# A change to a kernel

A Trainium2 kernel in raw Bass. Each change is traced through the code before it is run; then its result is given, and at the end why.

## The inputs

From the reference program:

~~~python
D_MODEL = 1024
BATCH = 1
SEQ = 512
DEPTH = 2
N_MIXERS = 2
HEAD_DIM = 64
N_HEADS = D_MODEL // HEAD_DIM
ATTN_WIDTH = N_HEADS * HEAD_DIM
ROPE_THETA = 10000.0
NORM_EPS = 1e-6
NSA_KV_HEADS = 2
NSA_GROUP = N_HEADS // NSA_KV_HEADS
NSA_KV_WIDTH = NSA_KV_HEADS * HEAD_DIM
NSA_BRANCHES = 3
CMP_LEN = 32
CMP_STRIDE = 16
CMP_HIDDEN = 256
SLC_LEN = 64
SLC_TOP = 16
WIN_LEN = 512
NSA_IN = ATTN_WIDTH + 6 * NSA_KV_WIDTH + ATTN_WIDTH + NSA_BRANCHES * N_HEADS
SLC_Q_BLOCK = 32
WIN_Q_BLOCK = 128
DIL_PATTERNS = ((128, 1), (512, 4), (2048, 16))
DIL_GROUP_HEADS = (N_HEADS - 2 * (N_HEADS // 3), N_HEADS // 3, N_HEADS // 3)
DIL_IN = 4 * ATTN_WIDTH
DIL_Q_BLOCK = 32
DEPTH_2 = 1
N_Q_HEADS = 8
N_KV_HEADS = 2
Q_PER_KV = N_Q_HEADS // N_KV_HEADS
ATTN_WIDTH_2 = N_Q_HEADS * HEAD_DIM
KV_WIDTH = N_KV_HEADS * HEAD_DIM
WINDOW = 128
ATTN_BLOCK = WINDOW
CONV_WIDTH = D_MODEL - ATTN_WIDTH_2
CONV_K = 3
IN_PROJ_WIDTH = ATTN_WIDTH_2 + 2 * KV_WIDTH + 3 * CONV_WIDTH
def setup_inputs(seed=0):
    out = dict(first_inputs(seed))
    for name, value in second_inputs(seed + 1).items():
        if name != "x":
            out[name + "_2"] = value
    return out
def setup_inputs(seed=0):
    import zlib
    import numpy as np
    out = dict(_drawn_inputs(seed))
    spreads = {}
    factors = {'norm_g': 5.637,
     'ada_b': 4.553,
     'nsa_pe_k': 8.0,
     'nsa_pe_v': 8.0,
     'nsa_ck_w1': 4.466,
     'nsa_ck_w2': 4.407,
     'norm1_g_2': 7.341,
     'q_norm_g_2': 8.0,
     'k_norm_g_2': 8.0,
     'sinks_2': 8.0,
     'attn_out_g_2': 8.0,
     'conv_out_g_2': 8.0,
     'norm2_g_2': 8.0,
     'peer_wq_2': 3.939,
     'peer_subkeys_2': 3.993,
     'peer_u_2': 4.387,
     'peer_v_2': 3.937}
    for name, (base, spread) in spreads.items():
        noise = np.random.default_rng([zlib.crc32(name.encode()), seed]).standard_normal(out[name].shape)
        drawn = base * np.exp(spread * noise) if base else spread * noise
        out[name] = jnp.asarray(drawn.astype(out[name].dtype))
    for name, factor in factors.items():
        out[name] = (out[name] * factor).astype(out[name].dtype)
    return out
~~~

## The kernel

This version passes the check below. Parts that the changes do not touch are left out, as marked.

~~~python
import math
from contextlib import ExitStack
import numpy as np
import concourse.bass as bass
from concourse import mybir
F32 = mybir.dt.float32
F32R = mybir.dt.float32r
U32 = mybir.dt.uint32
I32 = mybir.dt.int32
ALU = mybir.AluOpType
ACT = mybir.ActivationFunctionType
AX = mybir.AxisListType
# ... lines 13 to 16 left out
KD = D // P
DH = 64
# ... lines 19 to 29 left out
R = 4
RS = 3
PIECE = KD * P
# ... lines 33 to 39 left out
def offsets(widths):
    at, out = 0, {}
    for name, w in widths.items():
        out[name] = (at, at + w)
        at += w
# ... lines 45 to 57 stand in the diff
        def sb(name, shape, dt=F32):
            return ctx.enter_context(nc.sbuf_tensor(name, shape, dt))
        def sem(name):
            return ctx.enter_context(nc.semaphore(name))
        ps = ctx.enter_context(nc.psum_tensor("ps", [P, 8, 512], F32))
# ... lines 63 to 66 left out
        mod = sb("mod", [P, 96])
        amp = sb("amp", [P, 4, KD])
        csil = sb("csil", [P, 2, KD])
# ... lines 70 to 72 left out
        HR_AT, WR_AT = ARENA, ARENA + 2 * KD * T
# ... lines 74 to 77 left out
        def place(name, at, shape, dt=F32):
# ... lines 79 to 88 left out
        def S(name):
            a, b = SMALL_AT[name]
            return sml[:, a:b]
        def area(at, *shape):
            n = math.prod(shape)
            assert at + n <= ARENA, (at, shape)
            v = arena[:, at:at + n]
            if len(shape) == 2:
                v = v.rearrange("p (a b) -> p a b", b=shape[1])
            elif len(shape) == 3:
                v = v.rearrange("p (a b c) -> p a b c", b=shape[1], c=shape[2])
            return v
# ... lines 101 to 103 left out
        piece_in = [sem(f"piece_in{i}") for i in range(R)]
        piece_used = sem("piece_used")
# ... lines 106 to 114 left out
        class Work:
            asked = 0
            used = 0
# ... lines 118 to 133 stand in the diff
        def used_of(n):
            return n - sum(a < n for a in ada_list)
        def ask_pieces(sp, upto):
            while Work.asked < min(upto, N_PIECES):
                n = Work.asked
                if n >= R:
                    m = n - R
                    if m in split_of:
                        sp.wait_ge(lo_done, split_of[m] + 1)
                    elif m in ada_place:
                        sp.wait_ge(ada_used, ada_place[m] + 1)
                    else:
                        sp.wait_ge(piece_used, used_of(m + 1))
                sp.dma_start(ring[:, n % R, :], w_stream[n]).then_inc(piece_in[n % R], 16)
                Work.asked += 1
        def split_hi(act, n):
            i = split_of[n]
            assert i == Work.hi
            Work.hi += 1
            act.wait_ge(piece_in[n % R], 16 * (n // R + 1))
            if i >= RS:
                act.wait_ge(piece_used, used_of(split_list[i - RS] + 1))
            act.activation(w_split[:, i % RS, 0, :], ring[:, n % R, :], ACT.Copy).then_inc(hi_done, 1)
        def split_lo(pool, n):
            i = split_of[n]
            assert i == Work.lo
            Work.lo += 1
            pool.wait_ge(hi_done, i + 1)
# ... lines 162 to 167 stand in the diff
                pe.wait_ge(lo_done, split_of[n] + 1)
                return w_split[:, split_of[n] % RS, :, :]
            pe.wait_ge(piece_in[n % R], 16 * (n // R + 1))
            return ring[:, n % R, :]
        HI_LO = ((0, 0), (0, 1), (1, 0))
        def feature_unit(pe, n, bank, src, src_ready=None):
            w = piece_ready(pe, n)
            for k in range(KD):
                if src_ready:
                    src_ready.wait(pe, k + 1)
                for a, b in HI_LO:
# ... lines 179 to 200 stand in the diff
                        bank_free(pe, i)
                    for a, b in HI_LO:
                        mm = pe.matmul(ps[:, bank + i, 0:cols], src[b][:, k, tokens(i)], w[:, a, at:at + cols],
# ... lines 204 to 216 stand in the diff
                dve.scalar_tensor_tensor(out=total, in0=ring[:, piece % R, :], scalar=c, in1=total,
                                         op0=ALU.mult, op1=ALU.add).then_inc(ada_used, 1)
# ... lines 219 to 228 stand in the diff
        def class_tokens(r):
            return slice(r, T, TT)
        def phase():
            return nc.Block()
        class Since:
            def __init__(self, sem, base):
                self.sem, self.base = sem, base
            def wait(self, eng, n):
                eng.wait_ge(self.sem, self.base + n)
# ... lines 238 to 242 left out
        def norm_parts(tag, src, dst, sq, units, bank, amps, shifts, parts=None):
# ... lines 244 to 247 left out
            upper, done = since("norm_hi", units if parts else 0), since("norm_done", units if parts else 0)
            def dve_squares(dve):
                for k in range(0, units, 2):
                    dve.tensor_tensor(sq[:, k, :], src[:, k, :], src[:, k, :], ALU.mult).then_inc(sq_d.sem, 1)
            def act_squares(act):
                for k in range(1, units, 2):
                    act.activation(sq[:, k, :], src[:, k, :], ACT.Square).then_inc(sq_a.sem, 1)
# ... lines 255 to 315 left out
        class ColumnNorm:
# ... lines 317 to 353 left out
            def pe_sums(self, pe):
# ... lines 355 to 359 left out
                for s in range(self.sets):
                    self.squared.wait(pe, (KD - 1) * self.sets + s + 1)
                    for i in range(TT):
                        at = (2 + s) * TT + i
# ... lines 364 to 369 left out
            def pe_sums_stored(self, pe):
                self.squared.wait(pe, KD)
                for i in range(TT):
                    for k in range(KD):
                        at = i if k < KD - 1 else 2 * TT + i
# ... lines 375 to 382 left out
            def dve_chain(self, dve):
                def cols(t, s):
# ... lines 385 to 398 left out
                if self.sets == 2:
                    first = ps[:, 7, 5 * TT:6 * TT]
# ... lines 401 to 419 left out
            def dve_scale(self, dve):
                self.spread.wait(dve, 1)
                for k in range(KD + 1):
# ... lines 423 to 426 left out
                    if k >= 1:
                        self.upper.wait(dve, k)
                        dve.scalar_tensor_tensor(out=h_lo[:, k - 1, :], in0=ntmp[:, k - 1, :],
                                                 scalar=self.shifts[:, k - 1:k], in1=h_hi[:, k - 1, :].bitcast(F32),
                                                 op0=ALU.add, op1=ALU.subtract).then_inc(self.done.sem, 1)
# ... lines 432 to 442 left out
        n0 = ColumnNorm(0, amp[:, 0, :], mod[:, 0:8], (5,), stored=True)
# ... lines 444 to 450 left out
        turns = area(9216, 2, T)
# ... lines 452 to 458 stand in the diff
                sp.dma_start(sml[:, :], small_dram).then_inc(small_in, 16)
                sp.dma_start(pos_i, pos_in.partition_broadcast(P)).then_inc(pos_loaded, 16)
                ask_pieces(sp, R)
# ... lines 462 to 470 stand in the diff
                for i, name in enumerate(("c", "c2")):
                    act.activation(csil[:, i, :], S(name), ACT.Silu).then_inc(silu_done, 1)
                act.wait_ge(x_loaded, 32)
                n0.act_squares_stored(act)
# ... lines 475 to 487 stand in the diff
                n0.pe_sums_stored(pe)
                ada_chunk(pe, 0, ada_sum0, 6)
                n0.pe_spread(pe)
                ada_chunk(pe, 1, ada_sum0, 6)
            @block.vector
            def _(dve):
# ... lines 494 to 499 left out
                for i, quarter in enumerate((0.25, 0.0)):
# ... lines 501 to 516 left out
                    dve.tensor_scalar(wrap[:, i, :], wrap[:, i, :], -3.1415925, None,
# ... lines 518 to 533 stand in the diff
            def pe_part(pe, r):
# ... lines 535 to 552 left out
        def evacuated(order, sems):
            def wait(eng, i):
                eng.wait_ge(sems[order[i]], sum(o == order[i] for o in order[:i + 1]))
            return wait
        rp = area(0, 10, T)
        qr = area(5120, 10, T)
# ... lines 559 to 575 left out
        rope_nsa = rope_parts("r0", 10, lambda r: rp[:, r, :], rt1, rt2, lambda r: qr[:, r, :],
# ... lines 577 to 594 stand in the diff
                    if u >= 4:
                        rope_nsa[0](pe, u - 4)
                for kv, pe_name in enumerate(("pek", "pev")):
# ... lines 598 to 604 stand in the diff
                                o = ps[:, 6 + ch, kv * 64:kv * 64 + 2 * N_CMP].rearrange("p (g n) -> p g n", g=2)
                                wt = w[:, m * CMP_H + ch * P:m * CMP_H + (ch + 1) * P]
                                pe.matmul(o, wt, xc[:, kv, :, tap:tap + 8 * (N_CMP - 1) + 1:8],
                                          start=(tap == 0), stop=False)
                                mm = pe.matmul(o, wt, S(pe_name)[:, tap:tap + 1].unsqueeze(2).to_broadcast([P, 2, N_CMP]),
                                               start=False, stop=(tap == 15))
# ... lines 611 to 619 stand in the diff
                                  h1[:, 0, ch, g * N_CMP:(g + 1) * N_CMP], start=(ch == 0), stop=(ch == 1))
# ... lines 621 to 625 left out
                for u in range(15, 23):
                    if u < 17:
                        rope_nsa[4].wait(pe, u - 6)
                    elif u < 21:
# ... lines 630 to 636 stand in the diff
                    n = 14 if 12 <= u < 15 else u
                    act.wait_ge(piece_used, used_of(piece_of(n) + 1))
# ... lines 639 to 647 left out
                split_hi(act, piece_of(2))
                n0.act_upper(act)
                for u in range(1, 12):
# ... lines 651 to 657 stand in the diff
                    split_hi(act, piece_of(u))
# ... lines 659 to 663 left out
            def _(pool):
                parted = [piece_of(u) for u in range(2, 23)]
# ... lines 666 to 679 stand in the diff
                            ins = dve.tensor_copy(xc[par * DH:(par + 1) * DH, kv, g, :], pair[:, :, par])
                            if g * 2 + par < 3:
                                note("dve", ins)
# ... lines 683 to 690 stand in the diff
                    rows = slice(g * DH, (g + 1) * DH)
                    dve.tensor_copy(kcm[rows, g, 0:N_CMP], ps[rows, 6, 128:128 + N_CMP])
# ... lines 693 to 698 stand in the diff
        cmx = area(WORK + 1536, NH)
# ... lines 700 to 703 left out
        with phase() as block:
# ... lines 705 to 724 left out
            def _(act):
                for i in range(TT):
# ... lines 727 to 734 left out
                    act.activation(ptc, ps[:, 4, :], ACT.Copy).then_inc(c_copied, 1)
# ... lines 736 to 770 left out
        def attention(tag, block, units, work, finish, finish_pool=None, pe_filler=None, dve_filler=None, ask=0,
# ... lines 772 to 775 left out
            SB, PB, TB = 3, 4, 3
# ... lines 777 to 790 left out
            def copy(n, eng):
# ... lines 792 to 795 left out
                src, dst = ps[:, 3 + n % 2, 0:nb * P], prt[:, n % TB, 0:nb * P]
# ... lines 797 to 889 left out
        ks_pad = place("ks_pad", WR_AT + 4 * T, [2, 2, T])
# ... lines 891 to 912 left out
        def nsa_finish_pool(pool, o_read):
            for g in range(16):
# ... lines 915 to 917 left out
                    pool.wait_ge(added, g - 7)
# ... lines 919 to 941 stand in the diff
            @block.sync
            def _(sp):
                ask_pieces(sp, at + KD + R)
# ... lines 945 to 951 stand in the diff
                norm.pe_sums(pe)
            @block.vector
            def _(dve):
                dve_before(dve)
                for u in range(KD):
                    dve.wait_ge(piece_used, used_of(at + u + 1))
                    dve.scalar_tensor_tensor(out=xT[:, u, :], in0=ps[:, 4 + u % 3, :],
                                             scalar=gate_cols[:, u:u + 1], in1=xT[:, u, :],
                                             op0=ALU.mult, op1=ALU.add).then_inc(added_x.sem, 1)
                    norm.dve_total(dve, u)
            @block.scalar
            def _(act):
                for u in range(split_before, 3):
                    split_hi(act, at + u)
                act_before(act)
                norm.root_table(act)
                for u in range(KD):
                    if u + 3 < KD:
                        split_hi(act, at + u + 3)
                    norm.act_square(act, u, added_x)
            @block.gpsimd
            def _(pool):
                for u in range(split_before, 3):
                    split_lo(pool, at + u)
                if pool_before:
                    pool_before(pool)
                for u in range(3, KD):
                    split_lo(pool, at + u)
        def transposes(pe, src, units, read, done):
            for u in range(units):
# ... lines 982 to 985 left out
                mm.then_inc(done, 1)
        e_t, e_z, e_mod = sem("e_transposed"), sem("e_gated"), sem("e_mod")
        e_hi, e_lo = sem("e_hi"), sem("e_lo")
        with phase() as block:
            def dve5(dve):
                for u in range(KD + 2):
# ... lines 992 to 994 left out
                    if u >= 2:
                        k = u - 2
# ... lines 997 to 1005 stand in the diff
                dve.tensor_tensor(amp[:, 2, :], amp[:, 2, :], S("fg"), ALU.mult)
            n1 = ColumnNorm(0, amp[:, 1, :], mod[:, 24:32], (6,))
            def act5(act):
# ... lines 1009 to 1015 stand in the diff
# ... lines 1016 to 1023 left out
# ... lines 1024 to 1030 stand in the diff
        quarter, member = orders[:, 2 * P:2 * P + TT], orders[:, 2 * P + TT:2 * P + 2 * TT]
        share = orders[:, 2 * P + 2 * TT:]
        with phase() as block:
# ... lines 1034 to 1049 stand in the diff
                        v = u - 17
# ... lines 1051 to 1071 stand in the diff
                            rope_dil[3].wait(act, u - 3)
                        ins = act.activation(raw6[:, u % 4, :], b, ACT.Copy)
                    elif u < 24:
# ... lines 1075 to 1079 left out
                        else:
                            ins = act.activation(vt6[:, v % 2, :].rearrange("p (r a) -> p r a", r=TT),
                                                 b.rearrange("p (a r) -> p r a", r=TT), ACT.Copy)
# ... lines 1083 to 1104 stand in the diff
            for h in range(NH):
                u, keys = h // 2, kd_pad[:, h % 2]
                cols = slice(h * DH, (h + 1) * DH)
                if h < 6:
                    lo = max(i - 1, 0)
                    dil_units.append((qd[:, u, tile_tokens(i)], keys[:, u, lo * P:(i + 1) * P],
                                      C("band129")[:, (0 if i else P):2 * P],
                                      [vd[:, b, cols] for b in range(lo, i + 1)], BIG))
                else:
                    mask = C("causal")[:, T - P:T] if h < 11 else C("causal16")
# ... lines 1115 to 1121 stand in the diff
                v = note("dve", dve.reciprocal(r, den))
# ... lines 1123 to 1152 left out
        f_hi, f_lo = sem("f_hi"), sem("f_lo")
        dview = dden.rearrange("p (a b) -> p a b", b=NH)
        nview = dnmax.rearrange("p (a b) -> p a b", b=NH)
        with phase() as block:
            def act8(act):
# ... lines 1158 to 1169 left out
            def dve8(dve):
# ... lines 1171 to 1222 left out
                for u in range(KD + 2):
# ... lines 1224 to 1226 left out
                    if u >= 2:
                        k = u - 2
                        dve.wait_ge(f_hi, k + 1)
                        dve.tensor_tensor(h_lo[:, k, :], zd[:, k, :], h_hi[:, k, :].bitcast(F32),
                                          ALU.subtract).then_inc(f_lo, 1)
            def pe8(pe):
# ... lines 1233 to 1236 left out
                for u in range(KD):
# ... lines 1238 to 1242 left out
                    for g, lo, hi in groups:
# ... lines 1244 to 1247 left out
                        for i in range(TT):
                            cols = class_tokens(i) if g else tile_tokens(i)
                            mm = pe.matmul(ps[lo:hi, u % 4, cols], od[:, i, u * P + lo:u * P + hi], diag[:, g, i, :],
# ... lines 1251 to 1257 stand in the diff
        v9 = area(10240, TT, P)
# ... lines 1259 to 1269 left out
        q_sq, q_sum, q_var, q_root, q_norm = sem("q_sq"), sem("q_sum"), sem("q_var"), sem("q_root"), sem("q_norm")
# ... lines 1271 to 1285 stand in the diff
                    if u >= 3:
                        feature_unit(pe, base9 + u, u % 4, h_parts)
# ... lines 1288 to 1299 left out
                    if u == 4:
                        n2.gained.wait(pe, KD)
# ... lines 1302 to 1304 left out
            def _(act):
# ... lines 1306 to 1310 left out
                for u in range(15):
# ... lines 1312 to 1314 left out
                    act.wait_ge(piece_used, used_of(base9 + u + 1))
                    b = ps[:, u % 4, :]
                    if u < 5:
                        act.activation(raw9[:, u, :], b, ACT.Copy).then_inc(ev9["act"], 1)
# ... lines 1319 to 1375 left out
        for i in range(TT):
            for h in range(NQ2):
                g = h // 4
                lo = max(i - 1, 0)
# ... lines 1380 to 1399 left out
            def wait(self, eng, k):
                (na if k <= 4 else nb_)[7].wait(eng, (k - 1) % 4 + 1)
        m_ready = Halves()
        with phase() as block:
            def act11(act):
# ... lines 1405 to 1413 left out
            def dve11(dve):
                wn = wnmax.rearrange("p (a b) -> p a b", b=NQ2)
                wd = wden.rearrange("p (a b) -> p a b", b=NQ2)
                dve.tensor_tensor(se, wn, S("sinks").unsqueeze(1).to_broadcast([P, TT, NQ2]), ALU.add).then_inc(g_e, 1)
# ... lines 1418 to 1435 left out
            def pe11(pe):
                pe.wait_ge(g_o, 4)
                transposes(pe, o10, 4, g_a, g_t)
# ... lines 1439 to 1452 stand in the diff
        scv = scs.rearrange("p (s q) k -> p s (q k)", q=4)
        with phase() as block:
            @block.sync
            def _(sp):
                ask_pieces(sp, N_PIECES)
                sp.wait_ge(piece_used, used_of(base12 + 16))
                for m in range(RAWS):
                    sp.dma_start(t_raw[:, m, :], u_in[m]).then_inc(t_landed[m], 16)
# ... lines 1461 to 1467 stand in the diff
                    feature_unit(pe, base12 + u, u % 4, h_parts)
# ... lines 1469 to 1480 left out
            def out12(eng, who, u):
                if u < 16:
                    eng.wait_ge(piece_used, used_of(base12 + u + 1))
# ... lines 1484 to 1488 left out
                if who == "act":
                    eng.activation(dst, ps[:, u % 4, :], ACT.Copy).then_inc(ev12["act"], 1)
# ... lines 1491 to 1514 left out
        NT = T - P
# ... lines 1516 to 1553 left out
        QT, NQ = 4, 3
        NCH, QC = NT // CHUNK, CHUNK // QT
# ... lines 1556 to 1561 left out
        VB = 4
# ... lines 1563 to 1582 left out
        with phase() as block:
            @block.sync
            def _(sp):
                def load(m):
                    if m >= RAWS:
                        sp.wait_ge(t_lo, m - RAWS + 1)
                    sp.dma_start(t_raw[:, m % RAWS, :], table_tile(m)).then_inc(t_landed[m % RAWS], 16)
# ... lines 1590 to 1954 left out
def wide_pieces(w, chunks):
    cols = w.shape[1]
    n = -(-KD // chunks)
    out = np.zeros((n, P, PIECE), np.float32)
    for k in range(KD):
        at = k % chunks * cols
        out[k // chunks, :, at:at + cols] = w[k * P:(k + 1) * P]
    return out
def row_pieces(w):
    return w.reshape(KD, P, -1, PIECE).transpose(2, 0, 1, 3).reshape(-1, P, PIECE)
def columns(v):
    return v.reshape(-1, P).T
def constants():
    c = np.zeros((P, CONST_W), np.float32)
    def put(name, a):
        lo, hi = CONST_AT[name]
        c[:, lo:hi] = a.reshape(P, hi - lo)
# ... lines 1972 to 2001 left out
def token_orders():
# ... lines 2003 to 2007 left out
    return np.concatenate([spread, spread.T, quarter, member, np.tile(share, (P, TT))], 1)
def small_arrays(x):
    s = np.zeros((P, SMALL_W), np.float32)
    def put(name, a):
        lo, hi = SMALL_AT[name]
        s[:, lo:hi] = a.reshape(P, hi - lo)
# ... lines 2014 to 2034 left out
# ... lines 2035 to 2049 stand in the diff
    put("cmp_w1", np.concatenate([x[k][0].reshape(4, 4, P, CMP_H).transpose(0, 2, 1, 3).reshape(4, P, PIECE)
# ... lines 2051 to 2057 stand in the diff
        put(name, pieces_of(d[:, i * D:(i + 1) * D]))
    put("dil_out", pieces_of(x["dil_w_out"][0]))
# ... lines 2060 to 2094 left out
~~~

## The check

Each version is built for the chip and then run in the instruction-level simulator with its race detector on. The run must end, and the outputs must be finite and agree with the reference within bounds. A version can fail by a data race, a semaphore race, a deadlock, NaN or inf, wrong values, a read of memory that it has not written, or a refusal by the build. The simulator fills memory that was never written with NaN and refuses most reads of bytes that still belong to an earlier tile.

## Change 1, to the kernel above

~~~diff
--- before.py
+++ after.py
@@ -45,13 +45,45 @@
     return out, at
 CONST_AT, CONST_W = offsets(CONST)
 SMALL_AT, SMALL_W = offsets(SMALL)
-STREAM = [("ada0", 8), ("cmp_in", 2), ("ada1", 8), ("ksw", 2), ("q", 8), ("cmp_w1", 8), ("vsw", 3), ("z", 8),
-          ("ada2", 80), ("nsa_out", 8), ("dq", 8), ("dk", 8), ("dv", 8), ("dz", 8), ("dil_out", 8),
-          ("q2", 4), ("k2", 1), ("v2", 1), ("cc", 4), ("cu", 4), ("cb", 4), ("out2", 8),
-          ("wq", 16), ("subkeys", 2)]
-PIECE_AT, N_PIECES = offsets(dict(STREAM))
+def stream():
+    order = []
+    def load(name, count=1):
+        order.extend([name] * count)
+    load("ada", 12)
+    load("cmp_in", 2)
+    load("ada", 4)
+    load("ksw", 2)
+    load("q", 7)
+    load("ada")
+    load("q")
+    load("ada")
+    for _ in range(8):
+        load("cmp_w1")
+        load("ada")
+    for _ in range(3):
+        load("vsw")
+        load("ada", 2)
+    load("z")
+    for _ in range(4):
+        load("z")
+        load("ada", 2)
+    load("z", 3)
+    load("ada", 32)
+    load("nsa_out", 8)
+    for x in range(32):
+        load(("dq", "dk", "dv", "dz")[x // 8])
+        if 2 <= x < 18 or 22 <= x < 30:
+            load("ada")
+    for name, count in (("dil_out", 8), ("q2", 4), ("k2", 1), ("v2", 1), ("cc", 4), ("cu", 4), ("cb", 4), ("out2", 8),
+                        ("wq", 16), ("subkeys", 2)):
+        load(name, count)
+    return order
+STREAM = stream()
+N_PIECES = len(STREAM)
+PIECES = {name: [n for n, other in enumerate(STREAM) if other == name] for name in dict.fromkeys(STREAM)}
+MOD_ORDER = (0, 1, 2, 3, 11, 4, 5, 6, 7, 8, 9, 10)
 V_COLS = 2 * P + 3 * NH
-RAW = ("ada0", "ada1", "ada2", "cmp_w1", "subkeys")
+RAW = ("ada", "cmp_w1", "subkeys")
 def build(nc, w_stream, consts_in, small_dram, x_in, pos_in, perm_in, u_in, v_in, u_rows, out, gates_dram, gelu_dram):
     ctx = ExitStack()
     with ctx:
@@ -118,16 +150,14 @@
             hi = 0
             lo = 0
         split_of, n_split = {}, 0
-        for name, _ in STREAM:
-            for n in range(*PIECE_AT[name]):
-                if name not in RAW:
-                    split_of[n] = n_split
-                    n_split += 1
+        for n, name in enumerate(STREAM):
+            if name not in RAW:
+                split_of[n] = n_split
+                n_split += 1
         split_list = sorted(split_of)
         raw_used = {}
         hi_done, lo_done = sem("hi_done"), sem("lo_done")
-        ADA2 = PIECE_AT["ada2"]
-        ada_list = [*range(*PIECE_AT["ada0"]), *range(*PIECE_AT["ada1"]), *range(*ADA2)]
+        ada_list = PIECES["ada"]
         ada_place = {n: i for i, n in enumerate(ada_list)}
         ada_used = sem("ada_used")
         ada_taken = sem("ada_taken")
@@ -162,6 +192,8 @@
             pool.tensor_tensor(w_split[:, i % RS, 1, :], ring[:, n % R, :],
                                w_split[:, i % RS, 0, :].bitcast(F32), ALU.subtract).then_inc(lo_done, 1)
         def piece_ready(pe, n):
+            while Work.used in ada_place:
+                Work.used += 1
             assert n == Work.used, (n, Work.used)
             Work.used += 1
             if n in split_of:
@@ -179,22 +211,22 @@
                     mm = pe.matmul(ps[:, bank, :], w[:, a, k * P:(k + 1) * P], src[b][:, k, :],
                                    start=(k + a + b == 0), stop=(k == KD - 1 and a == 1))
             mm.then_inc(piece_used, 1)
-        def feature_group(pe, n, banks, src, src_ready):
+        def feature_group(pe, pieces, banks, src, src_ready):
             w = {}
             for k in range(KD):
                 src_ready.wait(pe, k + 1)
                 for j, bank in enumerate(banks):
                     if k == 0:
-                        w[j] = piece_ready(pe, n + j)
+                        w[j] = piece_ready(pe, pieces[j])
                     for a, b in HI_LO:
                         mm = pe.matmul(ps[:, bank, :], w[j][:, a, k * P:(k + 1) * P], src[b][:, k, :],
                                        start=(k + a + b == 0), stop=(k == KD - 1 and a == 1))
                     if k == KD - 1:
                         mm.then_inc(piece_used, 1)
-        def token_unit(pe, n, bank, cols, chunks, src, tokens, bank_free):
+        def token_unit(pe, pieces, bank, cols, chunks, src, tokens, bank_free):
             for k in range(KD):
                 if k % chunks == 0:
-                    w = piece_ready(pe, n + k // chunks)
+                    w = piece_ready(pe, pieces[k // chunks])
                 at = k % chunks * cols
                 for i in range(TT):
                     if k == 0:
@@ -204,13 +236,16 @@
                                        start=(k + a + b == 0), stop=(k == KD - 1 and a == 1))
                 if k % chunks == chunks - 1 or k == KD - 1:
                     mm.then_inc(piece_used, 1)
-        def ada_piece(dve, j, sums, which):
+        def ada_piece(dve, j, sums=None, total=None):
             piece, chunk, k = ada_list[j], j // KD, j % KD
-            total, c = sums[:, chunk % 2, :], csil[:, which, k:k + 1]
+            which = int(MOD_ORDER[chunk] >= 6)
+            c = csil[:, which, k:k + 1]
             dve.wait_ge(piece_in[piece % R], 16 * (piece // R + 1))
+            if total is None:
+                total = sums[:, chunk % 2, :]
+                if k == 0 and chunk >= 2:
+                    dve.wait_ge(ada_taken, chunk - 1)
             if k == 0:
-                if chunk >= 2:
-                    dve.wait_ge(ada_taken, chunk - 1)
                 dve.tensor_scalar(total, ring[:, piece % R, :], c, None, ALU.mult).then_inc(ada_used, 1)
             else:
                 dve.wait_ge(ada_used, j)
@@ -219,10 +254,17 @@
         def ada_chunk(pe, chunk, sums, bank):
             pe.wait_ge(ada_used, (chunk + 1) * KD)
             for b in range(KD):
-                col = chunk * KD + b
+                col = MOD_ORDER[chunk] * KD + b
                 mm = pe.matmul(ps[:, bank, col:col + 1], sums[:, chunk % 2, b * P:(b + 1) * P],
                                C("ones")[:, 0:1], start=True, stop=True)
             mm.then_inc(ada_taken, 1)
+        mod_taken = sem("mod_taken")
+        Work.taken = 0
+        def ada_take(dve, chunk, bank):
+            dve.wait_ge(ada_taken, chunk + 1)
+            cols = slice(MOD_ORDER[chunk] * KD, (MOD_ORDER[chunk] + 1) * KD)
+            dve.tensor_tensor(mod[:, cols], ps[:, bank, cols], S("adab")[:, cols], ALU.add).then_inc(mod_taken, 1)
+            Work.taken += 1
         h_parts = (h_hi, h_lo)
         def tile_tokens(i):
             return slice(i * P, (i + 1) * P)
@@ -452,7 +494,7 @@
         wrap = area(10240, 2, T)
         TWO_PI = (6.28125, 0.0019350051879882812, 3.019916050561733e-07)
         ada_sum0 = area(14336, 2, PIECE)
-        base2 = PIECE_AT["cmp_in"][0]
+        units2 = [*PIECES["cmp_in"], *PIECES["ksw"], *PIECES["q"], *PIECES["vsw"], *PIECES["z"]]
         with phase() as block:
             @block.sync
             def _(sp):
@@ -462,9 +504,9 @@
                 for k in range(0, KD, 4):
                     sp.dma_start(xT[:, k:k + 4, :], x_in[:, k:k + 4, :]).then_inc(x_loaded, 16)
                 sp.dma_start(cst[:, 0:CONST_FIRST], consts_in[:, 0:CONST_FIRST]).then_inc(const_in, 16)
-                ask_pieces(sp, PIECE_AT["ada1"][1])
+                ask_pieces(sp, ada_list[2 * KD - 1] + 1)
                 sp.dma_start(cst[:, CONST_FIRST:CONST_W], consts_in[:, CONST_FIRST:CONST_W]).then_inc(const_in, 16)
-                ask_pieces(sp, PIECE_AT["ada1"][1] + R)
+                ask_pieces(sp, ada_list[2 * KD - 1] + 1 + R)
             @block.scalar
             def _(act):
                 act.wait_ge(small_in, 16)
@@ -475,13 +517,13 @@
                 act.wait_ge(wrapped, 2)
                 act.activation(rope2[:, 0, :], wrap[:, 0, :], ACT.Sin)
                 act.activation(rope2[:, 1, :], wrap[:, 1, :], ACT.Sin)
-                split_hi(act, base2)
-                split_hi(act, base2 + 1)
+                split_hi(act, units2[0])
+                split_hi(act, units2[1])
                 n0.act_root(act)
             @block.gpsimd
             def _(pool):
-                split_lo(pool, base2)
-                split_lo(pool, base2 + 1)
+                split_lo(pool, units2[0])
+                split_lo(pool, units2[1])
             @block.tensor
             def _(pe):
                 pe.wait_ge(const_in, 16)
@@ -518,16 +560,15 @@
                                       ALU.max).then_inc(wrapped, 1)
                 dve.wait_ge(silu_done, 2)
                 for j in range(KD + 4):
-                    ada_piece(dve, j, ada_sum0, 0)
+                    ada_piece(dve, j, ada_sum0)
                 n0.dve_chain(dve)
                 for j in range(KD + 4, 2 * KD):
-                    ada_piece(dve, j, ada_sum0, 0)
+                    ada_piece(dve, j, ada_sum0)
                 dve.wait_ge(ada_taken, 2)
                 dve.tensor_tensor(mod[:, 0:16], ps[:, 6, 0:16], S("adab")[:, 0:16], ALU.add).then_inc(mod0_done, 1)
                 dve.wait_ge(mod0_done, 1)
                 dve.scalar_tensor_tensor(out=amp[:, 0, :], in0=mod[:, 8:16], scalar=1.0, in1=S("ng0"),
                                          op0=ALU.add, op1=ALU.mult).then_inc(mod0_done, 1)
-        Work.used += KD
         def rope_parts(tag, n, raw, t1, t2, dst, cos, sin, bank0, raw_ready):
             rotated, cosed = since("rope_rotated", n), since("rope_cosed", n)
             sined, roped = since("rope_sined", n), since("rope_roped", n)
@@ -577,18 +618,17 @@
                               C("cos"), C("sin"), 4, lambda eng, r: left2(eng, r + 2))
         z_bank = (4, 5, 0, 1, 2, 3, 4, 5)
         def piece_of(u):
-            return base2 + u + (8 if u >= 2 else 0) + (8 if u >= 12 else 0)
+            return units2[u]
         with phase() as block:
             @block.sync
             def _(sp):
-                ask_pieces(sp, PIECE_AT["z"][1] + R)
+                ask_pieces(sp, PIECES["z"][-1] + 1 + R)
             @block.tensor
             def _(pe):
                 def free(u):
                     if u >= 4:
                         left2(pe, u - 4)
-                feature_group(pe, base2, (0, 1), h_parts, n0.done)
-                Work.used += KD
+                feature_group(pe, units2[0:2], (0, 1), h_parts, n0.done)
                 for u in range(2, 12):
                     free(u)
                     feature_unit(pe, piece_of(u), u % 4, h_parts)
@@ -598,7 +638,7 @@
                     if kv == 0:
                         left2(pe, 1)
                     for q4 in range(4):
-                        w = piece_ready(pe, PIECE_AT["cmp_w1"][0] + kv * 4 + q4)
+                        w = piece_ready(pe, PIECES["cmp_w1"][kv * 4 + q4])
                         for m in range(4):
                             tap = 4 * q4 + m
                             for ch in range(2):
@@ -611,9 +651,11 @@
                         mm.then_inc(piece_used, 1)
                 rope_nsa[0](pe, 8)
                 rope_nsa[0](pe, 9)
-                token_unit(pe, PIECE_AT["vsw"][0], 0, V_COLS, 3, h_parts, tile_tokens,
+                token_unit(pe, PIECES["vsw"], 0, V_COLS, 3, h_parts, tile_tokens,
                            lambda pe, i: left2(pe, 8 + i))
                 pe.wait_ge(h1_done, 2)
+                ada_chunk(pe, 2, ada_sum0, 7)
+                ada_chunk(pe, 3, ada_sum0, 7)
                 for g in range(2):
                     for ch in range(2):
                         pe.matmul(ps[g * DH:(g + 1) * DH, 6, 128:128 + N_CMP], S("w2k")[:, ch * DH:(ch + 1) * DH],
@@ -630,7 +672,10 @@
                         left2(pe, 14)
                     else:
                         left2(pe, u - 6)
-                    feature_unit(pe, PIECE_AT["z"][0] + u - 15, z_bank[u - 15], h_parts)
+                    if u == 22:
+                        pe.wait_ge(mod_taken, 2)
+                        ada_chunk(pe, 4, ada_sum0, 7)
+                    feature_unit(pe, piece_of(u), z_bank[u - 15], h_parts)
             @block.scalar
             def _(act):
                 def unit(u):
@@ -651,7 +696,7 @@
                     split_hi(act, piece_of(u + 2))
                     if u >= 2:
                         unit(u)
-                act.wait_ge(piece_used, used_of(PIECE_AT["cmp_w1"][1]))
+                act.wait_ge(piece_used, used_of(PIECES["cmp_w1"][-1] + 1))
                 for kv in range(2):
                     act.activation(h1[:, kv, :, :], ps[:, 6:8, kv * 64:kv * 64 + 2 * N_CMP], ACT.Silu).then_inc(h1_done, 1)
                 for u in range(14, 17):
@@ -666,14 +711,16 @@
                 pool.memset(kcm, 0.0).then_inc(cmp_zero, 1)
                 pool.memset(vbd, 0.0).then_inc(cmp_zero, 1)
                 for u, n in enumerate(parted, 2):
+                    if 12 <= u < 15:
+                        rope_nsa[1](pool, u - 5)
                     split_lo(pool, n)
-                    if 5 <= u < 15:
+                    if 5 <= u < 12:
                         rope_nsa[1](pool, u - 5)
             @block.vector
             def _(dve):
                 n0.dve_scale(dve)
                 for kv in range(2):
-                    dve.wait_ge(piece_used, used_of(base2 + kv + 1))
+                    dve.wait_ge(piece_used, used_of(units2[kv] + 1))
                     for g in range(2):
                         pair = ps[g * DH:(g + 1) * DH, kv, :].rearrange("p (s par) -> p s par", par=2)
                         for par in range(2):
@@ -683,8 +730,14 @@
                             else:
                                 dve.wait_ge(dve_step, counts["dve"])
                                 ins.then_inc(ev2["dve"], 1)
-                for r in range(10):
+                for r in range(8):
                     rope_nsa[2](dve, r)
+                for j in range(2 * KD, 2 * KD + 10):
+                    ada_piece(dve, j, ada_sum0)
+                rope_nsa[2](dve, 8)
+                rope_nsa[2](dve, 9)
+                for j in range(2 * KD + 10, 4 * KD):
+                    ada_piece(dve, j, ada_sum0)
                 dve.wait_ge(cmp_sum, 1)
                 dve.wait_ge(cmp_zero, 2)
                 for g in range(2):
@@ -693,6 +746,11 @@
                 for a in range(4):
                     dve.tensor_copy(vbd[a * 32:a * 32 + N_CMP, a, :],
                                     ps[0:N_CMP, 7, 128 + (a % 2) * DH:128 + (a % 2 + 1) * DH])
+                ada_take(dve, 2, 7)
+                ada_take(dve, 3, 7)
+                for j in range(4 * KD, 5 * KD):
+                    ada_piece(dve, j, ada_sum0)
+                ada_take(dve, 4, 7)
         sc = area(WORK, NH * CMP_PAD)
         pc = area(WORK + 512, NH * CMP_PAD)
         ptc = area(WORK + 1024, 4 * P)
@@ -919,23 +977,23 @@
                 dst = ot[:, i, half * 512:(half + 1) * 512]
                 pool.tensor_tensor(dst, dst, gtmp[:, g % 2, :], ALU.add).then_inc(added, 1)
         ada_sum = place("ada_sum", HR_AT + 4 * T, [2, PIECE])
-        ada_pace, ada_after, due = (0, 0.25, 0.5, 0.75, 1.0), [], 0.0
+        NSA_ADA = 4 * KD
+        ada_pace, ada_after, due = (0, 0, 0, 0.375, 0.625), [], 0.0
         for unit in nsa_units:
             due += ada_pace[len(unit[3])]
-            ada_after.append(min(int(due), ADA2[1] - ADA2[0]))
-        assert ada_after[-1] == ADA2[1] - ADA2[0]
+            ada_after.append(min(int(due), NSA_ADA))
+        assert ada_after[-1] == NSA_ADA
         def ada_dve(dve, n):
             for j in range(ada_after[n - 1] if n else 0, ada_after[n]):
-                ada_piece(dve, 2 * KD + j, ada_sum, 0 if j < 4 * KD else 1)
+                ada_piece(dve, 5 * KD + j, ada_sum)
         def ada_pe(pe, n):
-            for chunk in range(10):
+            for chunk in range(4):
                 last = (chunk + 1) * KD - 1
                 if n == min(next(i for i, a in enumerate(ada_after) if a > last) + 2, len(nsa_units) - 1):
-                    ada_chunk(pe, 2 + chunk, ada_sum, 7)
+                    ada_chunk(pe, 5 + chunk, ada_sum, 7)
         with phase() as block:
             attention("nsa", block, nsa_units, WORK, nsa_finish, nsa_finish_pool, ada_pe, ada_dve,
-                      ADA2[1] + R, [(ks_pad, qr[:, 0:2, :])])
-        Work.used += ADA2[1] - ADA2[0]
+                      ada_list[9 * KD - 1] + 1 + R, [(ks_pad, qr[:, 0:2, :])])
         def out_projection(tag, block, at, ready, gate_cols, dve_before, pe_before, act_before, norm,
                            pool_before=None, split_before=0):
             added_x = since("added_x", KD)
@@ -945,7 +1003,7 @@
             @block.tensor
             def _(pe):
                 pe_before(pe)
-                feature_group(pe, at, (4, 5, 6), h_parts, ready)
+                feature_group(pe, range(at, at + 3), (4, 5, 6), h_parts, ready)
                 for u in range(3, KD):
                     added_x.wait(pe, u - 2)
                     feature_unit(pe, at + u, 4 + u % 3, h_parts)
@@ -997,9 +1055,9 @@
                         dve.wait_ge(e_hi, k + 1)
                         dve.tensor_tensor(h_lo[:, k, :], zs[:, k, :], h_hi[:, k, :].bitcast(F32),
                                           ALU.subtract).then_inc(e_lo, 1)
-                dve.tensor_tensor(mod[:, 16:96], ps[:, 7, 16:96], S("adab")[:, 16:96], ALU.add).then_inc(e_mod, 1)
+                dve.tensor_tensor(mod[:, 32:64], ps[:, 7, 32:64], S("adab")[:, 32:64], ALU.add).then_inc(e_mod, 1)
                 dve.wait_ge(e_mod, 1)
-                for i, (col, g) in enumerate(((32, "ng1"), (56, "n1g"), (80, "n2g"))):
+                for i, (col, g) in enumerate(((32, "ng1"), (56, "n1g"))):
                     v = note("dve", dve.scalar_tensor_tensor(out=amp[:, 1 + i, :], in0=mod[:, col:col + 8], scalar=1.0,
                                                              in1=S(g), op0=ALU.add, op1=ALU.mult))
                 dve.wait_ge(dve_step, v)
@@ -1009,7 +1067,7 @@
                 for u in range(KD):
                     act.wait_ge(e_z, u + 1)
                     act.activation(h_hi[:, u, :], zs[:, u, :], ACT.Copy).then_inc(e_hi, 1)
-            out_projection("e", block, PIECE_AT["nsa_out"][0], Since(e_lo, 0), mod[:, 16:24], dve5,
+            out_projection("e", block, PIECES["nsa_out"][0], Since(e_lo, 0), mod[:, 16:24], dve5,
                            lambda pe: transposes(pe, ot, KD, e_z, e_t), act5, n1)
         qd, kd = area(0, 8, T), area(4096, 8, T)
         zd = area(8192, 8, T)
@@ -1024,7 +1082,10 @@
         left6 = evacuated(order6, ev6)
         rope_dil = rope_parts("r6", 16, lambda r: raw6[:, r % 4, :], rt61, rt62,
                               lambda r: (qd if r < 8 else kd)[:, r % 8, :], C("cos"), C("sin"), 4, left6)
-        base6 = PIECE_AT["dq"][0]
+        units6 = [n for name in ("dq", "dk", "dv", "dz") for n in PIECES[name]]
+        ada_acc = ps[:, 6:8, :].rearrange("p a b -> p (a b)")
+        ada_sum6 = area(21504, 2, PIECE)
+        ada_moved = sem("ada_moved")
         orders_in = sem("orders_in")
         orders = area(23552, 2 * P + 2 * TT + TT * NH)
         to_tile, to_class = orders[:, 0:P], orders[:, P:2 * P]
@@ -1034,16 +1095,16 @@
             @block.sync
             def _(sp):
                 sp.dma_start(orders, perm_in).then_inc(orders_in, 16)
-                ask_pieces(sp, PIECE_AT["dz"][1] + R)
+                ask_pieces(sp, units6[-1] + 1 + R)
             @block.tensor
             def _(pe):
                 n1.pe_spread(pe)
-                feature_group(pe, base6, (0, 1, 2), h_parts, n1.done)
+                feature_group(pe, units6[0:3], (0, 1, 2), h_parts, n1.done)
                 for u in range(2, 32):
                     if u >= 4:
                         left6(pe, u - 4)
                     if u >= 3:
-                        feature_unit(pe, base6 + u, u % 4, h_parts)
+                        feature_unit(pe, units6[u], u % 4, h_parts)
                     if 2 <= u < 18:
                         rope_dil[0](pe, u - 2)
                     if 17 <= u < 25:
@@ -1051,21 +1112,29 @@
                         left6(pe, u - 1)
                         if v >= 2:
                             pe.wait_ge(v_taken, v - 1)
+                        else:
+                            pe.wait_ge(ada_moved, 2)
                         for i in range(TT):
                             mm = pe.transpose(ps[:, 6 + v % 2, i * P:(i + 1) * P],
                                               vt6[:, v % 2, i * P:(i + 1) * P], ident)
                         mm.then_inc(v_turned, 1)
+                    if u == 20:
+                        rope_dil[4].wait(pe, 16)
+                        ada_chunk(pe, 9, ada_sum6, 4)
+                        ada_chunk(pe, 10, ada_sum6, 4)
+                    if u == 30:
+                        ada_chunk(pe, 11, ada_sum6, 5)
             @block.scalar
             def _(act):
-                split_hi(act, base6)
+                split_hi(act, units6[0])
                 n1.act_root(act)
-                split_hi(act, base6 + 1)
-                split_hi(act, base6 + 2)
+                split_hi(act, units6[1])
+                split_hi(act, units6[2])
                 n1.act_upper(act)
                 for u in range(32):
                     if u + 3 < 32:
-                        split_hi(act, base6 + u + 3)
-                    act.wait_ge(piece_used, used_of(base6 + u + 1))
+                        split_hi(act, units6[u + 3])
+                    act.wait_ge(piece_used, used_of(units6[u] + 1))
                     b = ps[:, u % 4, :]
                     if u < 16:
                         if u >= 4:
@@ -1083,22 +1152,43 @@
                     else:
                         ins = act.activation(zd[:, u - 24, :], b, ACT.Silu)
                     ins.then_inc(ev6["act"], 1)
+                    if u in (7, 15):
+                        c = 9 + u // 8
+                        act.wait_ge(ada_used, (c + 1) * KD)
+                        act.activation(ada_sum6[:, c % 2, :], ada_acc, ACT.Copy).then_inc(ada_moved, 1)
             @block.gpsimd
             def _(pool):
                 for u in range(32):
-                    split_lo(pool, base6 + u)
+                    split_lo(pool, units6[u])
                     if 3 <= u < 19:
                         rope_dil[1](pool, u - 3)
             @block.vector
             def _(dve):
                 n1.dve_chain(dve)
                 n1.dve_scale(dve)
+                for j in range(9 * KD, 9 * KD + 2):
+                    ada_piece(dve, j, total=ada_acc)
                 for r in range(16):
+                    j = 9 * KD + 2 + r
+                    if j < 11 * KD:
+                        if j == 10 * KD:
+                            dve.wait_ge(ada_moved, 1)
+                        ada_piece(dve, j, total=ada_acc)
                     rope_dil[2](dve, r)
                 for v in range(8):
+                    if v >= 4:
+                        ada_piece(dve, 11 * KD + v - 4, ada_sum6)
                     dve.wait_ge(v_turned, v + 1)
                     dve.tensor_copy(vd[:, :, v * P:(v + 1) * P],
                                     ps[:, 6 + v % 2, :].rearrange("p (a b) -> p a b", b=P)).then_inc(v_taken, 1)
+                for j in range(11 * KD + 4, 12 * KD):
+                    ada_piece(dve, j, ada_sum6)
+                ada_take(dve, 9, 4)
+                ada_take(dve, 10, 4)
+                ada_take(dve, 11, 5)
+                dve.wait_ge(mod_taken, Work.taken)
+                dve.scalar_tensor_tensor(out=amp[:, 3, :], in0=mod[:, 80:88], scalar=1.0, in1=S("n2g"),
+                                         op0=ALU.add, op1=ALU.mult)
         kd_pad = place("kd_pad", HR_AT, [2, KD, T])
         dil_units = []
         for i in range(TT):
@@ -1115,7 +1205,7 @@
                     dil_units.append((qd[:, u, class_tokens(i)], keys[:, u, class_tokens(i)], mask,
                                       [vd[:, i, cols]], BIG))
         dr = sb("dr", [P, 2, 8])
-        out_f = PIECE_AT["dil_out"][0]
+        out_f = PIECES["dil_out"][0]
         def plain_finish(dst):
             def finish(dve, g, o, den, nmax, o_read):
                 r = dr[:, g % 2, :]
@@ -1251,7 +1341,7 @@
                                            start=True, stop=True)
                     mm.then_inc(f_t, 1)
             n2 = ColumnNorm(0, amp[:, 2, :], mod[:, 48:56], (5, 4), S("fg"))
-            out_projection("f", block, PIECE_AT["dil_out"][0], Since(f_lo, 0), mod[:, 40:48], dve8, pe8, act8, n2,
+            out_projection("f", block, PIECES["dil_out"][0], Since(f_lo, 0), mod[:, 40:48], dve8, pe8, act8, n2,
                            split_before=2)
         raw9, sq9, qn9 = area(0, 5, T), area(2560, 5, T), area(5120, 5, T)
         qr9 = area(7680, 5, T)
@@ -1271,15 +1361,15 @@
         hp_zero = sem("hp_zero")
         rope_two = rope_parts("r9", 5, lambda r: qn9[:, r, :], rt91, rt92, lambda r: qr9[:, r, :],
                               rope2[:, 0, :], rope2[:, 1, :], 4, lambda eng, r: eng.wait_ge(q_norm, r + 1))
-        base9 = PIECE_AT["q2"][0]
+        base9 = PIECES["q2"][0]
         with phase() as block:
             @block.sync
             def _(sp):
-                ask_pieces(sp, PIECE_AT["cb"][1] + R)
+                ask_pieces(sp, PIECES["cb"][-1] + 1 + R)
             @block.tensor
             def _(pe):
                 n2.pe_spread(pe)
-                feature_group(pe, base9, (0, 1, 2), h_parts, n2.done)
+                feature_group(pe, range(base9, base9 + 3), (0, 1, 2), h_parts, n2.done)
                 for u in range(1, 18):
                     if u >= 4:
                         left9(pe, u - 4)
@@ -1439,14 +1529,14 @@
                 na[2](pe)
                 nb_[2](pe)
             n3 = ColumnNorm(10240, amp[:, 3, :], mod[:, 72:80], (6,))
-            out_projection("g", block, PIECE_AT["out2"][0], m_ready, mod[:, 64:72], dve11, pe11, act11, n3)
+            out_projection("g", block, PIECES["out2"][0], m_ready, mod[:, 64:72], dve11, pe11, act11, n3)
         qp = area(0, 16, T)
         scs = area(8192, TT * 16, PK)
         order12 = ["act", "dve"] * 16
         ev12 = {"act": sem("ev12_act"), "dve": sem("ev12_dve")}
         left12 = evacuated(order12, ev12)
         k_sum = sem("k_sum")
-        base12, sub12 = PIECE_AT["wq"][0], PIECE_AT["subkeys"][0]
+        base12, sub12 = PIECES["wq"][0], PIECES["subkeys"][0]
         RAWS = 3
         t_raw = place("t_raw", WR_AT, [RAWS, PIECE])
         t_landed = [sem(f"t_landed{i}") for i in range(RAWS)]
@@ -1461,7 +1551,7 @@
             @block.tensor
             def _(pe):
                 n3.pe_spread(pe)
-                feature_group(pe, base12, (0, 1, 2), h_parts, n3.done)
+                feature_group(pe, range(base12, base12 + 3), (0, 1, 2), h_parts, n3.done)
                 for u in range(3, 16):
                     if u >= 4:
                         left12(pe, u - 4)
@@ -2035,15 +2125,13 @@
 def weight_stream(x):
     w = np.zeros((N_PIECES, P, PIECE), np.float32)
     def put(name, a):
-        lo, hi = PIECE_AT[name]
-        w[lo:hi] = a
+        w[PIECES[name]] = a
     def pairs(m, heads):
         return m.reshape(D, 2, heads // 2, DH).transpose(0, 2, 1, 3).reshape(D, heads * DH)
     n = x["nsa_w_in"][0]
     kc, vc, ks, vs_, kw, vw_ = (n[:, D + i * P:D + (i + 1) * P] for i in range(6))
-    first = row_pieces(x["ada_w"][0])
-    put("ada0", first[0:8])
-    put("ada1", first[8:16])
+    ada = np.concatenate([row_pieces(x["ada_w"][0]), row_pieces(x["ada_w"][1]), row_pieces(x["ada_w_2"][0])])
+    put("ada", np.concatenate([ada[KD * c:KD * (c + 1)] for c in MOD_ORDER]))
     put("cmp_in", pieces_of(np.concatenate([kc, vc], 1)))
     put("ksw", pieces_of(np.concatenate([ks, kw], 1)))
     put("q", pieces_of(pairs(n[:, :D], NH)))
@@ -2051,7 +2139,6 @@
                                   for k in ("nsa_ck_w1", "nsa_cv_w1")]))
     put("vsw", wide_pieces(np.concatenate([vs_, vw_, n[:, 2 * D + 6 * P:]], 1), 3))
     put("z", pieces_of(n[:, D + 6 * P:2 * D + 6 * P]))
-    put("ada2", np.concatenate([first[16:24], row_pieces(np.concatenate([x["ada_w"][1], x["ada_w_2"][0]], 1))]))
     put("nsa_out", pieces_of(x["nsa_w_out"][0]))
     d = x["dil_w_in"][0]
     for i, name in enumerate(("dq", "dk", "dv", "dz")):
~~~

### Trace

1. Hunks in order.
- The stream becomes an interleaved list with `PIECES` and `MOD_ORDER`.
- `split_of` and `ada_list` come from that list. `piece_ready` skips ada pieces. The group and token units take lists.
- `ada_piece` gains `total`. `ada_chunk` writes column `MOD_ORDER[chunk]`. `ada_take` and `mod_taken` are new.
- Norm phase: renamed piece indices.
- Projection phase: chunks 2, 3, 4 in `ada_sum0` and bank 7, with the pool order changed.
- NSA phase: 32 pieces, chunks 5 to 8.
- Phase e: reads mod 32:64, two amps.
- Dilated projection: chunks 9 and 10 accumulate in banks 6 and 7, are copied to `ada_sum6`, then summed in bank 4; chunk 11 goes to bank 5.
- Later phases and the host stream: renames and reordered data.

2. Stream positions. Ada 0-11, cmp_in 12-13, ada 14-17, ksw 18-19, q 20-26 and 28, ada 27 and 29. cmp_w1 at 30, 32, ..., 44 with ada 31..45; vsw 46, 49, 52. z is 55, 56, 59, 62, 65, 68-70; ada 71-102; nsa_out 103-110; dq starts at 111. Ada count: 12+4+2+8+6+8+32+24 = 96, which is 12 chunks of 8.

3. Does the host data agree? 3+3+6 chunks are concatenated and reordered by `MOD_ORDER`, and `which` is 1 for original chunks 6 and up. The old rule gave 0 through chunk 5. `w[PIECES[name]] = a` uses an index list. These agree.

4. Norm phase. Pieces 12 and 13 need slots of j=8 and 9, both used before `n0.dve_chain`, since the first loop runs j=0..11. So ScalarE can pass its two `split_hi` calls before `n0.act_root`. j=14 is piece 16, which waits `lo_done` of 12; the pool supplies it. SP asks through piece 21, whose slot owner is 17 (j=15). No cycle.

5. Projection phase, the tightest spot: ScalarE at u=10 does `split_hi` of unit 12, piece 46, before `unit(10)`. Piece 46 needs 42 (cmp_w1[6]) used, and 45 before it needs 41 (j=23).
- VectorE reaches j=16..25 after rope 7. Rope 7 needs TensorE's u=11, `unit(9)`, and the pool's rope 7.
- With the old pool order, rope 7 would follow `split_lo` of 46. The new `if 12 <= u < 15` puts rope 7 first, which cuts that cycle.
- TensorE reaches cmp_w1 after rope part 7 and does ropes 8 and 9 later, so it does not need `unit(10)`.

6. Next: u=11 splits piece 49, which needs 45 (j=25), still before rope 8 on VectorE. Then `unit(11)` releases ropes 8 and 9. The pool's rope 9 precedes `split_lo` of 52 and follows that of 49, whose high half exists. j=26 is piece 47, needing j=24; j=28 is 50, needing `lo_done` of 46; j=31 is 54, needing j=28. TensorE's `ada_chunk(pe, 3, ...)` waits 32 uses, none of which needs later TensorE work.

7. Does bank 7 collide? `pe.wait_ge(h1_done, 2)` precedes chunks 2 and 3, so ScalarE has finished reading. VectorE reads bank 7 only after `cmp_sum`, which follows both chunks and the compression matmuls. At u=22 TensorE waits `mod_taken` 2, which comes after VectorE's vbd copies and both takes. j=39 is piece 67, needing j=36, and 66 needs `lo_done` of 62; unit 22 is not involved. The semaphores hold each direction.

8. `ada_sum0` slots: chunk 4 waits `ada_taken` 3, so chunk 2 has been read; chunk 3 waits 2. The area is 14336..16384. Most other arrays of this phase are placed in left-out lines, so that overlap cannot be checked here.

9. NSA phase. The pace table totals 1.0 over lengths 3 and 4, where the old one totalled 2.5 over lengths 1 to 4. If each length occurs 32 times, old 80 and new 32 both come out exactly, as the assert wants; the unit list is left out. Chunk 7 waits `ada_taken` 6, given two units after chunk 5, at least about 12 units earlier. Columns are `MOD_ORDER[5..8]` = 4..7, so 32:64, which is the slice phase e reads. amp 2 uses 56:64, present. `mod[:, 16:24]` and 24:32 come from chunks 2 and 3, already taken.

10. Dilated projection positions: x_{2+i} is 113+2i and its ada piece 114+2i (j=72+i), i to 15; x22 is 149, j=88 is 150, j=95 is 164. `feature_group` asks 111, 112, 113, and u=3 skips 114 to 115; the assertion holds.

11. Legality of `ada_acc`: VectorE writes fp32 to PSUM, and the accumulate has the ring in SBUF as `in0` and one PSUM tensor as `in1`. The Trainium skill's PSUM page allows one PSUM tensor input and 4-byte writes. The per-partition scalar is in SBUF. The first piece, k=0, writes all 1024 columns before any read.

12. Does the norm still hold bank 6 or 7? j=72 follows `n1.dve_scale`, which waits `spread` and the upper parts, so the TensorE spread is finished. ScalarE reads `ada_acc` after `ada_used` 80; VectorE waits `ada_moved` 1 before j=80. The second copy follows 88, and no later ada piece uses the accumulator. TensorE's transposes into bank 6 and bank 7 begin behind `pe.wait_ge(ada_moved, 2)`. Exclusive use is enforced.

13. Can the ScalarE wait at u=7 block itself? j=79 sits before rope 5 (r=5) and needs ropes 0..4. Rope 4 needs TensorE u=6 and pool u=7, both fed by splits already issued. Piece 128 needs j=77, and 127 needs x7's low half. At u=15, j=87 (piece 144) needs j=85, and rope 12 needs TensorE u=14. The general split of x_{u+3} needs j=70+u, at r=u-4, behind rope u-5. There is slack throughout.

14. Chunk sums: TensorE at u=20 has passed `ada_moved` 2, so both `ada_sum6` slots are written, and `rope_dil[4].wait(pe, 16)` precedes bank 4; its definition is left out, but its NSA use gates reuse of banks 4 and 5. Chunk 11 uses slot 1 after `ada_taken` 10, so chunk 9 has been read. j=88 (150) needs x19's low half; j=90 (154) needs j=88; j=95 (164) needs j=93. ScalarE's split of x25 needs j=88 and VectorE reaches it at v=4, after v=3 turned at TensorE's u=20. It moves on.

15. Could `ada_take(dve, 9, 4)` read bank 4 while chunk 10 writes it? `ada_taken` 10 alone would allow it. But VectorE has already waited `v_turned` 8, raised at u=24 after chunk 10; TensorE matmuls complete in order. Closed. `Work.taken` is 6, so amp 3 reads settled mod columns 80:88.

16. `ada_sum6` spans 21504..23552, ending where `orders` starts. The visible arrays reach 12288 (`zd`). The sizes seen for vd, raw6, vt6 and two rope temporaries could fill up to 21504, but their offsets are left out.

17. Weighing: no visible cycle, race or wrong index was found. The riskiest new access is VectorE accumulating in banks 6 and 7 before the transposes, closed by `pe.wait_ge(ada_moved, 2)` and the j=80 wait. What remains is area placement in unseen lines. The forecast is a pass.

Verdict before the run: it passes the check (chance of passing: 80 in 100).

### Result

The version passed the check.

## Why change 1 passed

A near version deadlocked:

~~~text
DeadlockException: Deadlock detected!
simulate(): machine quiescent with 41 timeline(s) still parked — deadlock:
  Core 0: DVE waits for PL, PL waits for ACT, ACT waits for SP, SP waits for DVE.
  Core 0: DVE is stuck at I-1532 (EventSemaphore, just before kernel.py:592): rope_cos
~~~

From that version to this one:

~~~diff
--- before.py
+++ after.py
@@ -712,6 +712,8 @@
                 pool.memset(vbd, 0.0).then_inc(cmp_zero, 1)
                 for u, n in enumerate(parted, 2):
+                    if 12 <= u < 15:
+                        rope_nsa[1](pool, u - 5)
                     split_lo(pool, n)
-                    if 5 <= u < 15:
+                    if 5 <= u < 12:
                         rope_nsa[1](pool, u - 5)
             @block.vector
~~~

The tightest place is the projection phase. VectorE runs `rope_nsa[2](dve, r)` for r = 0 to 7 and only then `ada_piece` for j = 16 to 25. Piece 27 is j = 16, so SP, asking in order with R = 4, cannot load piece 31 until rope 7 has passed on VectorE. Piece 46, unit 12, comes later still.

In the near version the pool at u = 12 ran `split_lo(pool, n)` for piece 46 before `rope_nsa[1](pool, u - 5)`, which is rope 7. That gives the message's ring. DVE sits in `rope_cos` waiting for the pool. The pool waits `hi_done`, ScalarE waits `piece_in` of 46, and SP waits `ada_used`, which DVE raises only after rope 7. The message names the engines, not the piece; by count SP's likely stop is piece 31.

The passing version closes it with `if 12 <= u < 15:` ahead of `split_lo(pool, n)`. From ScalarE, rope 7 then needs unit 9 evacuated and, for TensorE's u = 11, piece 28 split; ScalarE does both at u = 9, before it waits for piece 46. Ropes 8 and 9 likewise precede the splits of 49 and 52. The rule is from the code: an in-order engine must not stand before a wait whose satisfaction needs its own later instruction.

The trace in hindsight. The forecast was right, and step 5 decided it: it found that the pool must do rope 7 before the split of piece 46. It named piece 45 needing j = 23; SP already stops at piece 31, which needs j = 16, in the same ring.

Step 6 is false in "`unit(11)` releases ropes 8 and 9": by `left2(eng, r + 2)` rope 8 needs unit 10 and only rope 9 needs unit 11. The order still holds.

Steps 8 and 16 rested on left-out area placements and step 9 on the left-out unit list; its "about 12 units earlier" was a guess. Step 14 used a left-out rope helper. The pass settles the placements, the total of 32 pieces and the helper for the simulator, not the guess; the check does not run on a chip.

To carry over. When pieces consumed by a further engine are interleaved into an in-order ring, check that no helper engine waits for a later piece that cannot load until an earlier piece is used, before doing the work that the consumer of that earlier piece needs.
